# A change to a kernel

A Trainium2 kernel in Tile for eight cores. Each change is traced through the code before it is run; then its result is given, and at the end why.

## The inputs

From the reference program:

~~~python
D_MODEL = 1024
BATCH = 1
SEQ = 2048
DEPTH = 1
N_META = 16
MIX_WIDTH = 2 * D_MODEL
DN_HEAD_DIM = 128
DN_WIDTH = D_MODEL
DN_HEADS = DN_WIDTH // DN_HEAD_DIM
DN_CONV = 4
CHUNK = 64
SC_WIDTH = MIX_WIDTH - DN_WIDTH
SC_CONV = 3
EPS = 1e-6
SPLITS = (
    3 * DN_WIDTH,
    4 * DN_WIDTH,
    4 * DN_WIDTH + DN_HEADS,
    4 * DN_WIDTH + 2 * DN_HEADS,
    4 * DN_WIDTH + 2 * DN_HEADS + SC_WIDTH,
    4 * DN_WIDTH + 2 * DN_HEADS + 2 * SC_WIDTH,
    4 * DN_WIDTH + 2 * DN_HEADS + 3 * SC_WIDTH,
)
IN_COLS = 4 * DN_WIDTH + 2 * DN_HEADS + 4 * SC_WIDTH
kernel_name = "hymba_gdn_shortconv_hybrid"
_drawn_inputs = setup_float32
def setup_float32(seed: int = 0) -> dict:
    key = jax.random.key(0)
    ks = jax.random.split(key, 12)
    x = jax.random.normal(ks[0], (BATCH, SEQ, D_MODEL), jnp.float32)
    meta_tokens = jax.random.normal(ks[1], (N_META, D_MODEL), jnp.float32)
    norm_g = 1.0 + 0.02 * jax.random.normal(ks[2], (DEPTH, D_MODEL), jnp.float32)
    w_in = jax.random.normal(ks[3], (DEPTH, D_MODEL, IN_COLS), jnp.float32) * (D_MODEL ** -0.5)
    dn_conv_w = jax.random.normal(ks[4], (DEPTH, DN_CONV, 3 * DN_WIDTH), jnp.float32) * (DN_CONV ** -0.5)
    dn_A_log = jnp.log(jax.random.uniform(ks[5], (DEPTH, DN_HEADS), jnp.float32, 1.0, 16.0))
    dt = jnp.exp(jax.random.uniform(ks[6], (DEPTH, DN_HEADS), jnp.float32, np.log(1e-3), np.log(1e-1)))
    dn_dt_bias = dt + jnp.log(-jnp.expm1(-dt))
    dn_out_g = 1.0 + 0.02 * jax.random.normal(ks[7], (DEPTH, DN_HEAD_DIM), jnp.float32)
    sc_conv_w = jax.random.normal(ks[8], (DEPTH, SC_CONV, SC_WIDTH), jnp.float32) * (SC_CONV ** -0.5)
    w_out = jax.random.normal(ks[9], (DEPTH, MIX_WIDTH, D_MODEL), jnp.float32) * (MIX_WIDTH ** -0.5)
    final_g = 1.0 + 0.02 * jax.random.normal(ks[10], (D_MODEL,), jnp.float32)
    return {"x": x, "meta_tokens": meta_tokens, "norm_g": norm_g, "w_in": w_in,
            "dn_conv_w": dn_conv_w, "dn_A_log": dn_A_log, "dn_dt_bias": dn_dt_bias,
            "dn_out_g": dn_out_g, "sc_conv_w": sc_conv_w, "w_out": w_out, "final_g": final_g}
def setup_float32(seed=0):
    import zlib
    import numpy as np
    out = dict(_drawn_inputs(seed))
    spreads = {}
    factors = {'meta_tokens': 3.271, 'norm_g': 2.956, 'dn_out_g': 7.781, 'final_g': 2.921}
    for name, (base, spread) in spreads.items():
        noise = np.random.default_rng([zlib.crc32(name.encode()), seed]).standard_normal(out[name].shape)
        drawn = base * np.exp(spread * noise) if base else spread * noise
        out[name] = __import__('jax').numpy.asarray(drawn.astype(out[name].dtype))
    for name, factor in factors.items():
        out[name] = (out[name] * factor).astype(out[name].dtype)
    return out
def setup_inputs():
    return {k: jnp.asarray(v).astype(jnp.bfloat16) for k, v in setup_float32(0).items()}
~~~

## The kernel

This version passes the check below.

~~~python
import numpy as np
import ml_dtypes
import concourse.bass as bass
from concourse import mybir
BF = mybir.dt.bfloat16
F32 = mybir.dt.float32
ALU = mybir.AluOpType
ACTF = mybir.ActivationFunctionType
GROUP = [list(range(8))]
D = 1024
NM = 16
NT = 17
POS = NT * 128
EPS = 1e-6
LEVELS = (2, 4, 8, 16, 32, 64)
NEG = -1e30
def input_shard_spec():
    return {}
def _consts():
    i = np.arange(128)
    ident = np.eye(128, dtype=np.float32)
    cum = (i[:, None] <= i[None, :]).astype(np.float32)
    strict = np.where(i[None, :] > i[:, None], 0.0, NEG).astype(np.float32)
    incl = np.where(i[None, :] >= i[:, None], 0.0, NEG).astype(np.float32)
    m1t = ((i[None, :] == i[:, None] + 1) & (i[:, None] % 2 == 0)).astype(np.float32)
    lev = []
    for b in LEVELS:
        even = np.array([c for c in range(128) if (c // b) % 2 == 0])
        lev.append((i[:, None] // b == even[None, :] // b + 1).astype(np.float32))
    bf = np.concatenate([ident, strict, incl, m1t] + lev, axis=1)
    return bf.astype(ml_dtypes.bfloat16), cum
def kernel(tc, ins, outs):
    nc = tc.nc
    out = outs[0]
    V, S, P, T = nc.vector, nc.scalar, nc.gpsimd, nc.tensor
    x, w_in, w_out = ins["x"], ins["w_in"], ins["w_out"]
    pid = nc.partition_id()
    cbf, cf32 = _consts()
    cbf_d = nc.inline_tensor(cbf, name="cbf")
    cf32_d = nc.inline_tensor(cf32, name="cf32")
    def after(inst, dep):
        tc.add_manual_dep(inst.ins, dep.ins.name,
                          mybir.DependencyInfo(mybir.DependencyClass.Sync, mybir.DependencyReason.DATA), reason="order")
    with (
        tc.sbuf_pool(name="big", bufs=1) as big,
        tc.sbuf_pool(name="work", bufs=2) as work,
        tc.psum_pool(name="ps", bufs=1) as ps,
    ):
        xo = big.tile([128, 2, D], BF, name="xo")
        for i in range(2):
            nc.sync.dma_start(out=xo[:, i, :], in_=x[0, bass.ds(pid * 128 + i * 1024, 128), :])
        C = big.tile([128, cbf.shape[1]], BF, name="C")
        nc.scalar.dma_start(out=C[:], in_=cbf_d[:, :])
        pr = big.tile([24, 128], BF, name="pr")
        nc.scalar.dma_start(out=pr[0:8, :], in_=ins["norm_g"][0].rearrange("(k p) -> k p", p=128))
        xm = big.tile([NM, D], BF, name="xm")
        nc.scalar.dma_start(out=xm[:], in_=ins["meta_tokens"][:, :])
        ident = C[:, 0:128]
        strict = C[:, 128:256]
        incl = C[:, 256:384]
        m1t = C[:, 384:512]
        levm = {b: C[:, 512 + 64 * n:576 + 64 * n] for n, b in enumerate(LEVELS)}
        cw = ins["dn_conv_w"]
        for j in range(4):
            nc.sync.dma_start(
                out=pr[8 + 3 * j:11 + 3 * j, :],
                in_=cw[0, j].rearrange("(s c) -> s c", s=3)[:, bass.ds(pid * 128, 128)],
            )
        nc.sync.dma_start(out=pr[20:23, :], in_=ins["sc_conv_w"][0, :, bass.ds(pid * 128, 128)])
        nc.sync.dma_start(out=pr[23:24, :], in_=ins["dn_out_g"][:, :])
        wv = w_in[0].rearrange("(k p) c -> p k c", p=128)
        wqkv = big.tile([128, 3, 8, 128], BF, name="wqkv", tag="wqkv")
        for s in range(3):
            nc.sync.dma_start(out=wqkv[:, s], in_=wv[:, :, bass.ds(pid * 128 + s * 1024, 128)])
        cum = big.tile([128, 128], F32, name="cum")
        nc.sync.dma_start(out=cum[:], in_=cf32_d[:, :])
        hd = big.tile([128, 2], BF, name="hd")
        nc.sync.dma_start(out=hd[:, 0:1], in_=ins["dn_A_log"][0:1, bass.ds(pid, 1)].to_broadcast([128, 1]))
        nc.sync.dma_start(out=hd[:, 1:2], in_=ins["dn_dt_bias"][0:1, bass.ds(pid, 1)].to_broadcast([128, 1]))
        onesf = big.tile([128, 128], F32, name="onesf")
        V.memset(onesf[:], 1.0)
        ones1 = big.tile([128, 1], BF, name="ones1")
        V.memset(ones1[:], 1.0)
        mhalf = big.tile([128, 4], F32, name="mhalf")
        V.memset(mhalf[:], -0.5)
        eb = big.tile([128, 1], F32, name="eb")
        V.memset(eb[:], EPS)
        hm = big.tile([128, 8, 128], BF, name="hm")
        V.memset(hm[:], 0.0)
        hmine = [big.tile([128, 8, 128], BF, name=f"hmine{i}") for i in range(2)]
        hx = [big.tile([128, 8, 8, 128], BF, name=f"hx{i}", tag=f"hx{i}") for i in range(2)]
        def rsq(a):
            p, n = a.shape
            P.tensor_scalar(a, a, EPS, None, ALU.add)
            P.tensor_tensor(a, a, mhalf[0:p, 0:n], ALU.pow)
        def scaled(src, n):
            sq = work.tile([128, D], BF, name="sq", bufs=1)
            ss = work.tile([128, 1], F32, name="ss")
            S.activation(sq[:n], src, ACTF.Square, scale=1.0 / 32, accum_out=ss[:n])
            rsq(ss[:n])
            xs = work.tile([128, D], BF, name="xs", tag="xs")
            V.tensor_scalar(xs[:n], src, ss[:n], None, ALU.mult)
            return xs
        def transp(xs, n, q):
            pt = ps.tile([128, 4, 128], F32, name="pt", tag="mm", bufs=2)
            for k in range(4):
                T.matmul(pt[:, k, 0:n], lhsT=xs[:n, (4 * q + k) * 128:(4 * q + k + 1) * 128],
                         rhs=ident[0:n, 0:n], start=True, stop=True)
            return pt
        xs0 = scaled(xo[:, 0, :], 128)
        pp = ps.tile([128, 24], F32, name="pp", tag="d", bufs=4)
        T.matmul(pp[:], lhsT=pr[:], rhs=ident[0:24, 0:24], start=True, stop=True)
        prT = big.tile([128, 24], F32, name="prT")
        V.tensor_copy(prT[:, 0:20], pp[:, 0:20])
        V.tensor_scalar(prT[:, 20:23], pp[:, 20:23], 0.5, None, ALU.mult)
        V.tensor_copy(prT[:, 23:24], pp[:, 23:24])
        dog = prT[:, 23:24]
        gT = prT[:, 0:8]
        bc = []
        with tc.collective(replica_groups=GROUP, shared_outs=[hx[0][:], hx[1][:]], sems=2) as cc:
            for i in range(2):
                xs = xs0 if i == 0 else scaled(xo[:, 1, :], 128)
                for q in range(2):
                    pt = transp(xs, 128, q)
                    V.tensor_tensor(hmine[i][:, 4 * q:4 * q + 4, :], pt[:],
                                    gT[:, 4 * q:4 * q + 4].unsqueeze(2).to_broadcast([128, 4, 128]), ALU.mult)
                cc.remote_dma_broadcast_einops(
                    hx[i][:].rearrange("p r k t -> p r (k t)"), hmine[i][:].rearrange("p k t -> p (k t)"),
                    remote_sem=cc.sems[i], repeat="R p c -> S p R c")
                bc.append(cc.last_trigger)
            for i in range(2):
                cc.wait_inc(cc.sems[i], 16, acquire=[hx[i][:]])
        xs = scaled(xm[:], NM)
        for q in range(2):
            pt = transp(xs, NM, q)
            V.tensor_tensor(hm[:, 4 * q:4 * q + 4, 112:128], pt[:, :, 0:NM],
                            gT[:, 4 * q:4 * q + 4].unsqueeze(2).to_broadcast([128, 4, NM]), ALU.mult)
        def late(o, i_):
            after(nc.sync.dma_start(out=o, in_=i_), bc[0])
        wz = big.tile([128, 8, 130], BF, name="wz")
        late(wz[:, :, 0:128], wv[:, :, bass.ds(pid * 128 + 3072, 128)])
        late(wz[:, :, 128:129], wv[:, :, bass.ds(pid + 4096, 1)])
        late(wz[:, :, 129:130], wv[:, :, bass.ds(pid + 4104, 1)])
        wsc = big.tile([128, 4, 8, 128], BF, name="wsc")
        for s in (1, 2, 0, 3):
            late(wsc[:, s], wv[:, :, bass.ds(pid * 128 + 4112 + s * 1024, 128)])
        wo = big.tile([128, 16, D], BF, name="wo")
        wov = w_out[0].rearrange("(k p) c -> p k c", p=128)
        for n in range(4):
            late(wo[:, 4 * n:4 * n + 4, :], wov[:, 4 * n:4 * n + 4, :])
        fg = big.tile([128, D], BF, name="fg")
        late(fg[:], ins["final_g"][:].unsqueeze(0).to_broadcast([128, D]))
        qk = big.tile([128, 2, POS], BF, name="qk")
        vT = big.tile([128, POS], BF, name="vT")
        P.memset(qk[:, :, 0:112], 0.0)
        P.memset(vT[:, 0:112], 0.0)
        pre = [big.tile([128, 3 + NM + 2048], BF, name=f"pre{s}", tag=f"pre{s}") for s in range(3)]
        for s in range(3):
            P.memset(pre[s][:, 0:3], 0.0)
        pss = ps.tile([128, 2, NT], F32, name="pss", tag="o", bufs=1)
        def proj(w, wi, dst_ps):
            for k in range(8):
                rhs = hm[:, k, 112:128] if wi == 0 else hx[(wi - 1) // 2][:, 4 * ((wi - 1) % 2):4 * ((wi - 1) % 2) + 4, k, :]
                T.matmul(dst_ps, lhsT=w[:, k, :], rhs=rhs, start=(k == 0), stop=(k == 7))
        def span(wi):
            return (0, NM) if wi == 0 else (NM + 512 * (wi - 1), 512)
        def qkv_window(wi):
            t0, n = span(wi)
            for s in (2, 1, 0):
                pm = ps.tile([128, 512], F32, name="pm", tag="mm", bufs=2)
                proj(wqkv[:, s], wi, pm[:, 0:n])
                S.copy(pre[s][:, 3 + t0:3 + t0 + n], pm[:, 0:n])
                cv = work.tile([128, 512], BF, name="cv")
                taps = [prT[:, 8 + 3 * j + s:9 + 3 * j + s] for j in range(4)]
                src = [pre[s][:, t0 + j:t0 + j + n] for j in range(4)]
                if s == 2:
                    P.tensor_scalar(cv[:, 0:n], src[0], taps[0], None, ALU.mult)
                    for j in range(1, 4):
                        tp = work.tile([128, 512], BF, name="tp")
                        P.tensor_scalar(tp[:, 0:n], src[j], taps[j], None, ALU.mult)
                        P.tensor_tensor(cv[:, 0:n], cv[:, 0:n], tp[:, 0:n], ALU.add)
                else:
                    V.tensor_scalar(cv[:, 0:n], src[0], taps[0], None, ALU.mult)
                    for j in range(1, 4):
                        V.scalar_tensor_tensor(cv[:, 0:n], src[j], taps[j], cv[:, 0:n], ALU.mult, ALU.add)
                dst = (qk[:, s, :] if s < 2 else vT[:])[:, 112 + t0:112 + t0 + n]
                S.activation(dst, cv[:, 0:n], ACTF.Silu)
            lo, hi = (0, 128) if wi == 0 else (112 + t0, 112 + t0 + n)
            sqk = work.tile([128, 2, 512], BF, name="sqk", bufs=1)
            V.tensor_tensor(sqk[:, :, 0:hi - lo], qk[:, :, lo:hi], qk[:, :, lo:hi], ALU.mult)
            for c in range(lo // 128, hi // 128):
                for s in range(2):
                    T.matmul(pss[:, s, c:c + 1], lhsT=sqk[:, s, c * 128 - lo:(c + 1) * 128 - lo], rhs=ones1[:],
                             start=True, stop=True)
        for wi in range(5):
            qkv_window(wi)
        zs = big.tile([128, NT, 128], BF, name="zs")
        ab = big.tile([128, 2, NT], F32, name="ab")
        for g0 in range(0, NT, 3):
            cs = list(range(g0, min(NT, g0 + 3)))
            pz = ps.tile([128, 3, 130], F32, name="pz", tag="mm", bufs=2)
            for n, c in enumerate(cs):
                w, cc_ = (c - 1) // 4, (c - 1) % 4
                for k in range(8):
                    l = hm[:, k, :] if c == 0 else hx[w // 2][:, 4 * (w % 2) + cc_, k, :]
                    T.matmul(pz[:, n, :], lhsT=l, rhs=wz[:, k, :], start=(k == 0), stop=(k == 7))
            m = len(cs)
            S.activation(zs[:, g0:g0 + m, :], pz[:, 0:m, 0:128], ACTF.Silu)
            V.tensor_copy(ab[:, :, g0:g0 + m].rearrange("p s c -> p c s"), pz[:, 0:m, 128:130])
        lnr = big.tile([128, 2, NT], F32, name="lnr")
        S.activation(lnr[:], pss[:], ACTF.Ln, bias=eb[:])
        V.tensor_scalar(lnr[:, 0, :], lnr[:, 0, :], -0.5, -0.5 * float(np.log(128.0)), ALU.mult, ALU.add)
        V.tensor_scalar(lnr[:, 1, :], lnr[:, 1, :], -0.5, None, ALU.mult)
        hdf = big.tile([128, 2], F32, name="hdf")
        V.tensor_copy(hdf[:], hd[:])
        na = big.tile([128, 1], F32, name="na")
        S.activation(na[:], hdf[:, 0:1], ACTF.Exp)
        V.tensor_scalar(na[:], na[:], -1.0, None, ALU.mult)
        V.tensor_scalar(ab[:, 0, :], ab[:, 0, :], hdf[:, 1:2], None, ALU.add)
        V.tensor_scalar(ab[:, 1, :], ab[:, 1, :], -1.0, None, ALU.mult)
        sp = big.tile([128, 2, NT], F32, name="sp")
        V.scalar_tensor_tensor(sp[:], ab[:], -1.0, ab[:], ALU.mult, ALU.min)
        S.activation(sp[:], sp[:], ACTF.Exp)
        S.activation(sp[:], sp[:], ACTF.Ln, bias=1.0)
        V.scalar_tensor_tensor(sp[:], ab[:], 0.0, sp[:], ALU.max, ALU.add)
        g = big.tile([128, NT], F32, name="g")
        V.tensor_scalar(g[:], sp[:, 0, :], na[:], None, ALU.mult)
        pg = ps.tile([128, 2, NT], F32, name="pg", tag="d", bufs=4)
        T.matmul(pg[:, 0, :], lhsT=cum[:], rhs=g[:], start=True, stop=True)
        T.matmul(pg[:, 1, :], lhsT=onesf[:], rhs=g[:], start=True, stop=True)
        G = big.tile([128, 2, NT], F32, name="G")
        V.tensor_copy(G[:], pg[:])
        Gc, Gt = G[:, 0, :], G[:, 1, :]
        b1 = big.tile([128, NT], F32, name="b1")
        V.tensor_tensor(b1[:], lnr[:, 1, :], Gc, ALU.subtract)
        e = big.tile([128, 2, NT], F32, name="e")
        V.tensor_tensor(e[:, 0, :], lnr[:, 0, :], Gc, ALU.add)
        V.tensor_tensor(e[:, 1, :], lnr[:, 1, :], Gc, ALU.add)
        V.tensor_tensor(e[:, 1, :], e[:, 1, :], sp[:, 1, :], ALU.subtract)
        ehl = big.tile([128, 2, 2, NT], BF, name="ehl")
        V.tensor_copy(ehl[:, 0], e[:])
        V.tensor_tensor(ehl[:, 1], e[:], ehl[:, 0], ALU.subtract)
        tmp = big.tile([128, NT], F32, name="tmp")
        V.tensor_tensor(tmp[:], Gt, b1[:], ALU.add)
        skd = big.tile([128, NT], F32, name="skd")
        S.activation(skd[:], tmp[:], ACTF.Exp)
        beta = big.tile([128, NT], F32, name="beta")
        S.activation(beta[:], sp[:, 1, :], ACTF.Exp, scale=-1.0)
        gl = big.tile([128, NT], F32, name="gl")
        S.activation(gl[:], Gt, ACTF.Exp)
        s2 = big.tile([128, NT], F32, name="s2")
        S.activation(s2[:], e[:, 1, :], ACTF.Exp)
        V.tensor_scalar(s2[:], s2[:], -1.0, None, ALU.mult)
        mixc = [big.tile([128, 8, 128], BF, name=f"mixc{i}") for i in range(2)]
        mixd = [big.tile([128, 8, 128], BF, name=f"mixd{i}") for i in range(2)]
        ch = big.tile([128, 2 + NM + 2048], BF, name="ch", tag="pre0")
        P.memset(ch[:, 0:2], 0.0)
        def sc_window(wi):
            t0, n = span(wi)
            pc = ps.tile([128, 512], F32, name="pc", tag="mm", bufs=2)
            proj(wsc[:, 1], wi, pc[:, 0:n])
            scc = work.tile([128, 512], BF, name="scc")
            S.copy(scc[:, 0:n], pc[:, 0:n])
            ph = ps.tile([128, 512], F32, name="ph", tag="mm", bufs=2)
            proj(wsc[:, 2], wi, ph[:, 0:n])
            V.tensor_tensor(ch[:, 2 + t0:2 + t0 + n], ph[:, 0:n], scc[:, 0:n], ALU.mult)
            if wi == 0:
                return
            y = work.tile([128, 512], BF, name="y", tag="cv")
            V.tensor_scalar(y[:], ch[:, t0:t0 + n], prT[:, 20:21], None, ALU.mult)
            for j in range(1, 3):
                V.scalar_tensor_tensor(y[:], ch[:, t0 + j:t0 + j + n], prT[:, 20 + j:21 + j], y[:], ALU.mult, ALU.add)
            pb = ps.tile([128, 512], F32, name="pb", tag="mm", bufs=2)
            proj(wsc[:, 0], wi, pb[:])
            yb = work.tile([128, 512], BF, name="yb")
            V.tensor_tensor(yb[:], pb[:], y[:], ALU.mult)
            pz = ps.tile([128, 512], F32, name="pzz", tag="mm", bufs=2)
            proj(wsc[:, 3], wi, pz[:])
            th = work.tile([128, 512], BF, name="th")
            S.activation(th[:], pz[:], ACTF.Tanh, scale=0.5)
            zz = work.tile([128, 512], BF, name="zz", tag="tp")
            V.scalar_tensor_tensor(zz[:], th[:], 1.0, pz[:], ALU.add, ALU.mult)
            w = wi - 1
            P.tensor_tensor(mixc[w // 2][:, 4 * (w % 2):4 * (w % 2) + 4, :], yb[:].rearrange("p (s t) -> p s t", t=128),
                            zz[:].rearrange("p (s t) -> p s t", t=128), ALU.mult)
        yfull = {}
        for b in LEVELS:
            for par in range(2):
                yt = big.tile([128, 4, 128], BF, name=f"yf{b}_{par}")
                P.memset(yt[:], 0.0)
                yfull[b, par] = yt
        Sf = big.tile([128, 128], F32, name="Sf")
        V.memset(Sf[:], 0.0)
        Sb = None
        def dp(shape, name):
            return ps.tile(shape, F32, name=name, tag="d", bufs=4)
        class Grp:
            pass
        def st_decay(G_):
            cs, n = G_.cs, G_.n
            p0, p1, W = cs[0] * 128, (cs[-1] + 1) * 128, n * 128
            pe2 = dp([128, 4, 128], "pe2")
            for m, c in enumerate(cs):
                for t in range(2):
                    T.matmul(pe2[:, m, :], lhsT=ehl[:, t, 0, c:c + 1].to_broadcast([128, 128]), rhs=ident,
                             start=(m == 0 and t == 0), stop=(t == 1), skip_group_check=True)
            F = work.tile([128, 512], BF, name="F")
            S.activation(F[:, 0:W], pe2[:, 0:n, :].rearrange("p c t -> p (c t)"), ACTF.Exp)
            G_.qd = qd = work.tile([128, 512], BF, name="qd")
            P.tensor_tensor(qd[:, 0:W], qk[:, 0, p0:p1], F[:, 0:W], ALU.mult)
            T.matmul(pe2[:, 0:n, :], lhsT=ident, rhs=incl.unsqueeze(1).to_broadcast([128, n, 128]), start=False, stop=True,
                     skip_group_check=True)
            G_.D2 = D2 = work.tile([128, 4, 128], BF, name="D2")
            for m, c in enumerate(cs):
                S.activation(D2[:, m, :], pe2[:, m, :], ACTF.Exp, bias=b1[:, c:c + 1])
            pe1 = dp([128, 4, 128], "pe1")
            T.matmul(pe1[:, 0:n, :], lhsT=ident, rhs=strict.unsqueeze(1).to_broadcast([128, n, 128]), start=True, stop=False,
                     skip_group_check=True)
            for m, c in enumerate(cs):
                for t in range(2):
                    T.matmul(pe1[:, m, :], lhsT=ehl[:, t, 1, c:c + 1].to_broadcast([128, 128]), rhs=ident,
                             start=False, stop=(t == 1), skip_group_check=True)
            G_.D1 = D1 = work.tile([128, 4, 128], BF, name="D1")
            for m, c in enumerate(cs):
                S.activation(D1[:, m, :], pe1[:, m, :], ACTF.Exp, bias=b1[:, c:c + 1])
        def st_prod(G_):
            cs, n = G_.cs, G_.n
            G_.nT = nT = work.tile([128, 4, 128], BF, name="nT")
            G_.kq = kq = work.tile([128, 4, 2, 128], BF, name="kq")
            for h in range(0, n, 2):
                m2 = min(2, n - h)
                pk = dp([128, 2, 256], "pk")
                for m in range(h, h + m2):
                    c = cs[m]
                    T.matmul(pk[:, m - h, :], lhsT=qk[:, 1, c * 128:(c + 1) * 128], rhs=qk[:, :, c * 128:(c + 1) * 128],
                             start=True, stop=True)
                V.scalar_tensor_tensor(nT[:, h:h + m2, :], pk[:, 0:m2, 128:256], -1.0, G_.D1[:, h:h + m2, :], ALU.mult, ALU.mult)
                V.tensor_tensor(kq[:, h:h + m2, 1, :], pk[:, 0:m2, 0:128], G_.D2[:, h:h + m2, :], ALU.mult)
        def st_tok(G_):
            cs, n, kq = G_.cs, G_.n, G_.kq
            G_.vn = vn = work.tile([128, 4, 2, 128], BF, name="vn")
            for h in range(0, n, 2):
                m2 = min(2, n - h)
                pt = dp([128, 2, 256], "ptk")
                for m in range(h, h + m2):
                    c = cs[m]
                    T.matmul(pt[:, m - h, 0:128], lhsT=qk[:, 1, c * 128:(c + 1) * 128], rhs=ident, start=True, stop=True)
                    T.matmul(pt[:, m - h, 128:256], lhsT=vT[:, c * 128:(c + 1) * 128], rhs=ident, start=True, stop=True)
                    S.activation(kq[:, m, 0, :], pt[:, m - h, 0:128], ACTF.Copy, scale=skd[:, c:c + 1])
                    S.activation(vn[:, m, 1, :], pt[:, m - h, 0:128], ACTF.Copy, scale=s2[:, c:c + 1])
                    S.activation(vn[:, m, 0, :], pt[:, m - h, 128:256], ACTF.Copy, scale=beta[:, c:c + 1])
        def st_init(G_):
            n = G_.n
            G_.XX = XX = work.tile([128, 2, 4, 128], BF, name="XX")
            P.tensor_tensor(XX[:, 1, 0:n, :], G_.nT[:, 0:n, :], m1t.unsqueeze(1).to_broadcast([128, n, 128]), ALU.mult)
            P.tensor_tensor(XX[:, 1, 0:n, :], XX[:, 1, 0:n, :], ident.unsqueeze(1).to_broadcast([128, n, 128]), ALU.add)
            px = dp([128, 4, 128], "px")
            for m in range(n):
                T.matmul(px[:, m, :], lhsT=XX[:, 1, m, :], rhs=ident, start=True, stop=True)
            S.copy(XX[:, 0, 0:n, :], px[:, 0:n, :])
        def st_level(G_, b):
            n, XX, nT = G_.n, G_.XX, G_.nT
            nb = 64 // b
            Y = yfull[b, G_.gi % 2]
            vX = XX[:].rearrange("p s c (m two b) -> p s c m two b", two=2, b=b)
            vY = Y[:].rearrange("p c (m two b) -> p c m two b", two=2, b=b)
            py = dp([128, 4, 64], "py")
            for m in range(n):
                T.matmul(py[:, m, :], lhsT=nT[:, m, :], rhs=vX[:, 0, m, :, 0, :], start=True, stop=True)
            V.tensor_tensor(vY[:, 0:n, :, 0, :], py[:, 0:n, :].rearrange("p c (m b) -> p c m b", b=b),
                            levm[b].rearrange("p (m b) -> p m b", b=b).unsqueeze(1).to_broadcast([128, n, nb, b]), ALU.mult)
            pz = dp([128, 2, 4, 64], "pz2")
            for m in range(n):
                T.matmul(pz[:, 1, m, :], lhsT=Y[:, m, :], rhs=vX[:, 1, m, :, 1, :], start=True, stop=True)
            if b == 64:
                V.tensor_tensor(vX[:, 1, 0:n, 0, 1, :], pz[:, 1, 0:n, :], vX[:, 1, 0:n, 0, 1, :], ALU.add)
                return
            for m in range(n):
                T.matmul(pz[:, 0, m, :], lhsT=XX[:, 1, m, :], rhs=vY[:, m, :, 0, :], start=True, stop=True)
            a = XX[:]
            both = bass.AP(a.tensor, a.offset, [a.ap[0], [512 + b, 2], [2 * b, n * nb], [1, b]])
            src = pz[:, :, 0:n, :].rearrange("p s c (m b) -> p s (c m) b", b=b)
            V.tensor_tensor(both, src, both, ALU.add)
        def st_uw(G_):
            n, kq = G_.n, G_.kq
            G_.uw = uw = work.tile([128, 4, 2, 128], BF, name="uw")
            G_.at = at = work.tile([128, 4, 128], BF, name="at")
            G_.qe = qe = work.tile([128, 4, 128], BF, name="qe")
            for h in range(0, n, 2):
                m2 = min(2, n - h)
                pu = dp([128, 2, 256], "pu")
                for m in range(h, h + m2):
                    T.matmul(pu[:, m - h, :], lhsT=G_.XX[:, 1, m, :], rhs=G_.vn[:, m, :, :], start=True, stop=True)
                S.copy(uw[:, h:h + m2, :, :], pu[:, 0:m2, :].rearrange("p c (s d) -> p c s d", s=2))
            for h in range(0, n, 2):
                m2 = min(2, n - h)
                pa = dp([128, 2, 256], "pa")
                for m in range(h, h + m2):
                    T.matmul(pa[:, m - h, :], lhsT=uw[:, m, 1, :], rhs=kq[:, m, :, :], start=True, stop=True)
                S.copy(at[:, h:h + m2, :], pa[:, 0:m2, 0:128])
                V.tensor_tensor(qe[:, h:h + m2, :], pa[:, 0:m2, 128:256],
                                G_.qd[:, h * 128:(h + m2) * 128].rearrange("p (c d) -> p c d", d=128), ALU.add)
        def st_scan(G_):
            nonlocal Sb
            cs, n, kq, uw = G_.cs, G_.n, G_.kq, G_.uw
            po = None
            for m, c in enumerate(cs):
                if c < NT - 1:
                    pS = ps.tile([128, 128], F32, name="pS", tag="s", bufs=1)
                    T.matmul(pS[:], lhsT=kq[:, m, 0, :], rhs=uw[:, m, 0, :], start=True, stop=(c == 0))
                    if c > 0:
                        T.matmul(pS[:], lhsT=G_.at[:, m, :], rhs=Sb[:], start=False, stop=True)
                So = Sb
                if c < NT - 1:
                    Sb = work.tile([128, 128], BF, name="Sb", bufs=3)
                    V.scalar_tensor_tensor(Sb[:], Sf[:], gl[:, c:c + 1], pS[:], ALU.mult, ALU.add)
                    V.scalar_tensor_tensor(Sf[:], Sf[:], gl[:, c:c + 1], pS[:], ALU.mult, ALU.add)
                if c > 0:
                    if po is None:
                        po = ps.tile([128, 4, 128], F32, name="po", tag="o", bufs=1)
                    T.matmul(po[:, m, :], lhsT=kq[:, m, 1, :], rhs=uw[:, m, 0, :], start=True, stop=False)
                    T.matmul(po[:, m, :], lhsT=G_.qe[:, m, :], rhs=So[:], start=False, stop=True)
            G_.po = po
        def st_out(G_):
            cs, n, po = G_.cs, G_.n, G_.po
            c0 = cs[0]
            so = work.tile([128, 4], F32, name="so")
            og = work.tile([128, 4, 128], BF, name="og")
            for m in range(n):
                S.activation(og[:, m, :], po[:, m, :], ACTF.Square, scale=float(128 ** -0.5), accum_out=so[:, m:m + 1])
            rsq(so[:])
            og = work.tile([128, 4, 128], BF, name="og")
            for m, c in enumerate(cs):
                V.scalar_tensor_tensor(og[:, m, :], po[:, m, :], so[:, m:m + 1], zs[:, c, :], ALU.mult, ALU.mult)
            pot = dp([128, 4, 128], "pot")
            for m in range(n):
                T.matmul(pot[:, m, :], lhsT=og[:, m, :], rhs=ident, start=True, stop=True)
            w = (c0 - 1) // 4
            S.activation(mixd[w // 2][:, 4 * (w % 2):4 * (w % 2) + 4, :], pot[:], ACTF.Copy, scale=dog)
        mixcr = [big.tile([128, 8, 128], BF, name=f"mixcr{i}", tag=f"pre{i + 1}") for i in range(2)]
        mixdr = [big.tile([128, 8, 128], BF, name=f"mixdr{i}", tag=("wqkv", "ydr")[i]) for i in range(2)]
        fin = [big.tile([128, 8, D], BF, name=f"fin{i}", tag=f"hx{i}") for i in range(2)]
        def exchange(dst, src):
            with tc.collective(replica_groups=GROUP, shared_outs=[dst[:]], sems=1) as cc:
                cc.remote_dma_broadcast_einops(dst[:], src[:], remote_sem=cc.sems[0], rearrange="R p S c -> S p R c")
                cc.wait_inc(cc.sems[0], 16, acquire=[dst[:]])
        def out_proj(i):
            hf = work.tile([128, D], F32, name="hf", bufs=1)
            pws = [ps.tile([128, 512], F32, name="pw", tag="mm", bufs=2) for _ in range(2)]
            for s, mr in ((1, mixcr[i]), (0, mixdr[i])):
                for q in range(2):
                    for r in range(8):
                        T.matmul(pws[q][:], lhsT=mr[:, r, :], rhs=wo[:, s * 8 + r, q * 512:(q + 1) * 512],
                                 start=(s == 1 and r == 0), stop=(s == 0 and r == 7))
            for q in range(2):
                V.tensor_tensor(hf[:, q * 512:(q + 1) * 512], pws[q][:], xo[:, i, q * 512:(q + 1) * 512], ALU.add)
            sq = work.tile([128, D], BF, name="sq", bufs=1)
            ss = work.tile([128, 1], F32, name="ss")
            S.activation(sq[:], hf[:], ACTF.Square, scale=1.0 / 32, accum_out=ss[:])
            rsq(ss[:])
            of = work.tile([128, D], BF, name="of", tag="xs")
            V.scalar_tensor_tensor(of[:], hf[:], ss[:], fg[:], ALU.mult, ALU.mult)
            with tc.collective(replica_groups=GROUP, shared_outs=[fin[i][:]], sems=1) as cc:
                cc.remote_dma_broadcast_einops(fin[i][:], of[:], remote_sem=cc.sems[0], repeat="R p c -> S p R c")
                cc.wait_inc(cc.sems[0], 16, acquire=[fin[i][:]])
            nc.sync.dma_start(out=out[0, i * 1024:(i + 1) * 1024, :].rearrange("(r p) c -> p r c", p=128), in_=fin[i][:])
        def run(groups, fillers):
            gs = []
            for gi, cs in groups:
                o = Grp()
                o.gi, o.cs, o.n = gi, cs, len(cs)
                gs.append(o)
            for f in (st_decay, st_prod, st_tok, st_init):
                for o in gs:
                    f(o)
            for b in LEVELS:
                for o in gs:
                    st_level(o, b)
            for o in gs:
                st_uw(o)
            for o in gs:
                st_scan(o)
                if o.cs[0] > 0:
                    st_out(o)
        run([(0, [0])], [])
        sc_window(0)
        for i in range(2):
            run([(1 + 2 * i, list(range(1 + 8 * i, 5 + 8 * i))), (2 + 2 * i, list(range(5 + 8 * i, 9 + 8 * i)))], [])
            sc_window(1 + 2 * i)
            sc_window(2 + 2 * i)
            exchange(mixcr[i], mixc[i])
            exchange(mixdr[i], mixd[i])
            out_proj(i)
~~~

## The check

Each version is built for the chip and then run in the instruction-level simulator with its race detector on. The run must end, and the outputs must be finite and agree with the reference within bounds. A version can fail by a data race, a semaphore race, a deadlock, NaN or inf, wrong values, a read of memory that it has not written, or a refusal by the build. The simulator fills memory that was never written with NaN and refuses most reads of bytes that still belong to an earlier tile. Tile gives a tile its slot at its first write; tiles of one tag take their slots in the order in which the code first writes them, while other ready work may be reordered; a deadlock over slots is found when the kernel is built.

## Change 1, to the kernel above

~~~diff
--- before.py
+++ after.py
@@ -85,9 +85,9 @@
         V.memset(mhalf[:], -0.5)
         eb = big.tile([128, 1], F32, name="eb")
         V.memset(eb[:], EPS)
-        hm = big.tile([128, 8, 128], BF, name="hm")
+        hm = big.tile([128, 8, 128], BF, name="hm", tag="hm")
         V.memset(hm[:], 0.0)
-        hmine = [big.tile([128, 8, 128], BF, name=f"hmine{i}") for i in range(2)]
+        hmine = [big.tile([128, 8, 128], BF, name=f"hmine{i}", tag=f"hmine{i}") for i in range(2)]
         hx = [big.tile([128, 8, 8, 128], BF, name=f"hx{i}", tag=f"hx{i}") for i in range(2)]
         def rsq(a):
             p, n = a.shape
@@ -159,9 +159,14 @@
             P.memset(pre[s][:, 0:3], 0.0)
         pss = ps.tile([128, 2, NT], F32, name="pss", tag="o", bufs=1)
         def proj(w, wi, dst_ps):
+            for _ in gproj(w, wi, dst_ps):
+                pass
+        def gproj(w, wi, dst_ps):
             for k in range(8):
                 rhs = hm[:, k, 112:128] if wi == 0 else hx[(wi - 1) // 2][:, 4 * ((wi - 1) % 2):4 * ((wi - 1) % 2) + 4, k, :]
                 T.matmul(dst_ps, lhsT=w[:, k, :], rhs=rhs, start=(k == 0), stop=(k == 7))
+                if wi:
+                    yield
         def span(wi):
             return (0, NM) if wi == 0 else (NM + 512 * (wi - 1), 512)
         def qkv_window(wi):
@@ -170,30 +175,30 @@
                 pm = ps.tile([128, 512], F32, name="pm", tag="mm", bufs=2)
                 proj(wqkv[:, s], wi, pm[:, 0:n])
                 S.copy(pre[s][:, 3 + t0:3 + t0 + n], pm[:, 0:n])
-                cv = work.tile([128, 512], BF, name="cv")
+                cv = work.tile([128, 512], BF, name="cv", tag="cv", bufs=3)
                 taps = [prT[:, 8 + 3 * j + s:9 + 3 * j + s] for j in range(4)]
-                src = [pre[s][:, t0 + j:t0 + j + n] for j in range(4)]
-                if s == 2:
-                    P.tensor_scalar(cv[:, 0:n], src[0], taps[0], None, ALU.mult)
-                    for j in range(1, 4):
-                        tp = work.tile([128, 512], BF, name="tp")
-                        P.tensor_scalar(tp[:, 0:n], src[j], taps[j], None, ALU.mult)
-                        P.tensor_tensor(cv[:, 0:n], cv[:, 0:n], tp[:, 0:n], ALU.add)
-                else:
-                    V.tensor_scalar(cv[:, 0:n], src[0], taps[0], None, ALU.mult)
-                    for j in range(1, 4):
-                        V.scalar_tensor_tensor(cv[:, 0:n], src[j], taps[j], cv[:, 0:n], ALU.mult, ALU.add)
+                S.activation(cv[:, 0:n], pm[:, 0:n], ACTF.Copy, scale=taps[3])
+                for j in range(3):
+                    V.scalar_tensor_tensor(cv[:, 0:n], pre[s][:, t0 + j:t0 + j + n], taps[j], cv[:, 0:n], ALU.mult, ALU.add)
                 dst = (qk[:, s, :] if s < 2 else vT[:])[:, 112 + t0:112 + t0 + n]
                 S.activation(dst, cv[:, 0:n], ACTF.Silu)
             lo, hi = (0, 128) if wi == 0 else (112 + t0, 112 + t0 + n)
-            sqk = work.tile([128, 2, 512], BF, name="sqk", bufs=1)
+            sqk = work.tile([128, 2, 512], BF, name="sqk", tag="xs")
             V.tensor_tensor(sqk[:, :, 0:hi - lo], qk[:, :, lo:hi], qk[:, :, lo:hi], ALU.mult)
+            return sqk, lo, hi
+        def ssq(args):
+            sqk, lo, hi = args
             for c in range(lo // 128, hi // 128):
                 for s in range(2):
                     T.matmul(pss[:, s, c:c + 1], lhsT=sqk[:, s, c * 128 - lo:(c + 1) * 128 - lo], rhs=ones1[:],
                              start=True, stop=True)
+        ms = tc.manual_schedule(engines={mybir.EngineType.PE})
+        ms.__enter__()
+        pend = []
         for wi in range(5):
-            qkv_window(wi)
+            pend.append(qkv_window(wi))
+            if wi >= 2:
+                ssq(pend.pop(0))
         zs = big.tile([128, NT, 128], BF, name="zs")
         ab = big.tile([128, 2, NT], F32, name="ab")
         for g0 in range(0, NT, 3):
@@ -207,6 +212,87 @@
             m = len(cs)
             S.activation(zs[:, g0:g0 + m, :], pz[:, 0:m, 0:128], ACTF.Silu)
             V.tensor_copy(ab[:, :, g0:g0 + m].rearrange("p s c -> p c s"), pz[:, 0:m, 128:130])
+        while pend:
+            ssq(pend.pop(0))
+        mixc = [big.tile([128, 8, 128], BF, name=f"mixc{i}") for i in range(2)]
+        mixd = [big.tile([128, 8, 128], BF, name=f"mixd{i}") for i in range(2)]
+        ch = big.tile([128, 2 + NM + 2048], BF, name="ch", tag="pre0")
+        P.memset(ch[:, 0:2], 0.0)
+        def sc_window(wi):
+            t0, n = span(wi)
+            pc = ps.tile([128, 512], F32, name="pc", tag="mm", bufs=2)
+            yield from gproj(wsc[:, 1], wi, pc[:, 0:n])
+            scc = work.tile([128, 512], BF, name="scc", tag="cv", bufs=3)
+            S.copy(scc[:, 0:n], pc[:, 0:n])
+            ph = ps.tile([128, 512], F32, name="ph", tag="mm", bufs=2)
+            yield from gproj(wsc[:, 2], wi, ph[:, 0:n])
+            V.tensor_tensor(ch[:, 2 + t0:2 + t0 + n], ph[:, 0:n], scc[:, 0:n], ALU.mult)
+            if wi == 0:
+                return
+            y = work.tile([128, 512], BF, name="y", tag="cv", bufs=3)
+            V.tensor_scalar(y[:], ch[:, t0:t0 + n], prT[:, 20:21], None, ALU.mult)
+            for j in range(1, 3):
+                V.scalar_tensor_tensor(y[:], ch[:, t0 + j:t0 + j + n], prT[:, 20 + j:21 + j], y[:], ALU.mult, ALU.add)
+            pb = ps.tile([128, 512], F32, name="pb", tag="mm", bufs=2)
+            yield from gproj(wsc[:, 0], wi, pb[:])
+            yb = y
+            V.tensor_tensor(yb[:], pb[:], y[:], ALU.mult)
+            pz = ps.tile([128, 512], F32, name="pzz", tag="mm", bufs=2)
+            yield from gproj(wsc[:, 3], wi, pz[:])
+            th = work.tile([128, 512], BF, name="th")
+            S.activation(th[:], pz[:], ACTF.Tanh, scale=0.5)
+            zz = th
+            V.scalar_tensor_tensor(zz[:], th[:], 1.0, pz[:], ALU.add, ALU.mult)
+            w = wi - 1
+            P.tensor_tensor(mixc[w // 2][:, 4 * (w % 2):4 * (w % 2) + 4, :], yb[:].rearrange("p (s t) -> p s t", t=128),
+                            zz[:].rearrange("p (s t) -> p s t", t=128), ALU.mult)
+        def fillers():
+            for wi in range(5):
+                yield from sc_window(wi)
+                if wi in (2, 4):
+                    exchange(mixcr[wi // 2 - 1], mixc[wi // 2 - 1])
+            for i in range(2):
+                yield from out_sc(i)
+                done.append(i)
+        done = []
+        mixcr = [big.tile([128, 8, 128], BF, name=f"mixcr{i}", tag=f"hmine{i}") for i in range(2)]
+        mixdr = [big.tile([128, 8, 128], BF, name=f"mixdr{i}", tag=("wqkv", "hm")[i]) for i in range(2)]
+        fin = [big.tile([128, 8, D], BF, name=f"fin{i}", tag=f"hx{i}") for i in range(2)]
+        hf = [big.tile([128, D], F32, name=f"hf{i}", tag=f"pre{i + 1}") for i in range(2)]
+        def exchange(dst, src):
+            with tc.collective(replica_groups=GROUP, shared_outs=[dst[:]], sems=1) as cc:
+                cc.remote_dma_broadcast_einops(dst[:], src[:], remote_sem=cc.sems[0], rearrange="R p S c -> S p R c")
+                cc.wait_inc(cc.sems[0], 16, acquire=[dst[:]])
+        def out_half(mr, s, q):
+            pw = ps.tile([128, 512], F32, name="pw", tag="mm", bufs=2)
+            for r in range(8):
+                T.matmul(pw[:], lhsT=mr[:, r, :], rhs=wo[:, s * 8 + r, q * 512:(q + 1) * 512],
+                         start=(r == 0), stop=(r == 7))
+                yield
+            return pw
+        def out_sc(i):
+            for q in range(2):
+                pw = yield from out_half(mixcr[i], 1, q)
+                V.tensor_tensor(hf[i][:, q * 512:(q + 1) * 512], pw[:], xo[:, i, q * 512:(q + 1) * 512], ALU.add)
+        def out_dn(i):
+            h = hf[i]
+            for q in range(2):
+                pw = yield from out_half(mixdr[i], 0, q)
+                V.tensor_tensor(h[:, q * 512:(q + 1) * 512], pw[:], h[:, q * 512:(q + 1) * 512], ALU.add)
+            sq = work.tile([128, D], BF, name="sq", bufs=1)
+            ss = work.tile([128, 1], F32, name="ss")
+            S.activation(sq[:], h[:], ACTF.Square, scale=1.0 / 32, accum_out=ss[:])
+            rsq(ss[:])
+            of = work.tile([128, D], BF, name="of", tag="xs")
+            V.scalar_tensor_tensor(of[:], h[:], ss[:], fg[:], ALU.mult, ALU.mult)
+            with tc.collective(replica_groups=GROUP, shared_outs=[fin[i][:]], sems=1) as cc:
+                cc.remote_dma_broadcast_einops(fin[i][:], of[:], remote_sem=cc.sems[0], repeat="R p c -> S p R c")
+                cc.wait_inc(cc.sems[0], 16, acquire=[fin[i][:]])
+            nc.sync.dma_start(out=out[0, i * 1024:(i + 1) * 1024, :].rearrange("(r p) c -> p r c", p=128), in_=fin[i][:])
+        FL = fillers()
+        def fill(k):
+            for _ in range(k):
+                next(FL, None)
         lnr = big.tile([128, 2, NT], F32, name="lnr")
         S.activation(lnr[:], pss[:], ACTF.Ln, bias=eb[:])
         V.tensor_scalar(lnr[:, 0, :], lnr[:, 0, :], -0.5, -0.5 * float(np.log(128.0)), ALU.mult, ALU.add)
@@ -223,6 +309,7 @@
         S.activation(sp[:], sp[:], ACTF.Exp)
         S.activation(sp[:], sp[:], ACTF.Ln, bias=1.0)
         V.scalar_tensor_tensor(sp[:], ab[:], 0.0, sp[:], ALU.max, ALU.add)
+        fill(24)
         g = big.tile([128, NT], F32, name="g")
         V.tensor_scalar(g[:], sp[:, 0, :], na[:], None, ALU.mult)
         pg = ps.tile([128, 2, NT], F32, name="pg", tag="d", bufs=4)
@@ -251,38 +338,6 @@
         s2 = big.tile([128, NT], F32, name="s2")
         S.activation(s2[:], e[:, 1, :], ACTF.Exp)
         V.tensor_scalar(s2[:], s2[:], -1.0, None, ALU.mult)
-        mixc = [big.tile([128, 8, 128], BF, name=f"mixc{i}") for i in range(2)]
-        mixd = [big.tile([128, 8, 128], BF, name=f"mixd{i}") for i in range(2)]
-        ch = big.tile([128, 2 + NM + 2048], BF, name="ch", tag="pre0")
-        P.memset(ch[:, 0:2], 0.0)
-        def sc_window(wi):
-            t0, n = span(wi)
-            pc = ps.tile([128, 512], F32, name="pc", tag="mm", bufs=2)
-            proj(wsc[:, 1], wi, pc[:, 0:n])
-            scc = work.tile([128, 512], BF, name="scc")
-            S.copy(scc[:, 0:n], pc[:, 0:n])
-            ph = ps.tile([128, 512], F32, name="ph", tag="mm", bufs=2)
-            proj(wsc[:, 2], wi, ph[:, 0:n])
-            V.tensor_tensor(ch[:, 2 + t0:2 + t0 + n], ph[:, 0:n], scc[:, 0:n], ALU.mult)
-            if wi == 0:
-                return
-            y = work.tile([128, 512], BF, name="y", tag="cv")
-            V.tensor_scalar(y[:], ch[:, t0:t0 + n], prT[:, 20:21], None, ALU.mult)
-            for j in range(1, 3):
-                V.scalar_tensor_tensor(y[:], ch[:, t0 + j:t0 + j + n], prT[:, 20 + j:21 + j], y[:], ALU.mult, ALU.add)
-            pb = ps.tile([128, 512], F32, name="pb", tag="mm", bufs=2)
-            proj(wsc[:, 0], wi, pb[:])
-            yb = work.tile([128, 512], BF, name="yb")
-            V.tensor_tensor(yb[:], pb[:], y[:], ALU.mult)
-            pz = ps.tile([128, 512], F32, name="pzz", tag="mm", bufs=2)
-            proj(wsc[:, 3], wi, pz[:])
-            th = work.tile([128, 512], BF, name="th")
-            S.activation(th[:], pz[:], ACTF.Tanh, scale=0.5)
-            zz = work.tile([128, 512], BF, name="zz", tag="tp")
-            V.scalar_tensor_tensor(zz[:], th[:], 1.0, pz[:], ALU.add, ALU.mult)
-            w = wi - 1
-            P.tensor_tensor(mixc[w // 2][:, 4 * (w % 2):4 * (w % 2) + 4, :], yb[:].rearrange("p (s t) -> p s t", t=128),
-                            zz[:].rearrange("p (s t) -> p s t", t=128), ALU.mult)
         yfull = {}
         for b in LEVELS:
             for par in range(2):
@@ -295,7 +350,11 @@
         def dp(shape, name):
             return ps.tile(shape, F32, name=name, tag="d", bufs=4)
         class Grp:
-            pass
+            def t(self, name):
+                return name if self.n > 1 else name + "_0"
+            @property
+            def b(self):
+                return 4 if self.n > 1 else 1
         def st_decay(G_):
             cs, n = G_.cs, G_.n
             p0, p1, W = cs[0] * 128, (cs[-1] + 1) * 128, n * 128
@@ -304,13 +363,13 @@
                 for t in range(2):
                     T.matmul(pe2[:, m, :], lhsT=ehl[:, t, 0, c:c + 1].to_broadcast([128, 128]), rhs=ident,
                              start=(m == 0 and t == 0), stop=(t == 1), skip_group_check=True)
-            F = work.tile([128, 512], BF, name="F")
+            F = work.tile([128, W], BF, name="F", tag=G_.t("F"), bufs=G_.b)
             S.activation(F[:, 0:W], pe2[:, 0:n, :].rearrange("p c t -> p (c t)"), ACTF.Exp)
-            G_.qd = qd = work.tile([128, 512], BF, name="qd")
+            G_.qd = qd = F
             P.tensor_tensor(qd[:, 0:W], qk[:, 0, p0:p1], F[:, 0:W], ALU.mult)
             T.matmul(pe2[:, 0:n, :], lhsT=ident, rhs=incl.unsqueeze(1).to_broadcast([128, n, 128]), start=False, stop=True,
                      skip_group_check=True)
-            G_.D2 = D2 = work.tile([128, 4, 128], BF, name="D2")
+            G_.D2 = D2 = work.tile([128, n, 128], BF, name="D2", tag=G_.t("D2"), bufs=G_.b)
             for m, c in enumerate(cs):
                 S.activation(D2[:, m, :], pe2[:, m, :], ACTF.Exp, bias=b1[:, c:c + 1])
             pe1 = dp([128, 4, 128], "pe1")
@@ -320,13 +379,13 @@
                 for t in range(2):
                     T.matmul(pe1[:, m, :], lhsT=ehl[:, t, 1, c:c + 1].to_broadcast([128, 128]), rhs=ident,
                              start=False, stop=(t == 1), skip_group_check=True)
-            G_.D1 = D1 = work.tile([128, 4, 128], BF, name="D1")
+            G_.D1 = D1 = work.tile([128, n, 128], BF, name="D1", tag=G_.t("D1"), bufs=G_.b)
             for m, c in enumerate(cs):
                 S.activation(D1[:, m, :], pe1[:, m, :], ACTF.Exp, bias=b1[:, c:c + 1])
         def st_prod(G_):
             cs, n = G_.cs, G_.n
-            G_.nT = nT = work.tile([128, 4, 128], BF, name="nT")
-            G_.kq = kq = work.tile([128, 4, 2, 128], BF, name="kq")
+            G_.nT = nT = work.tile([128, n, 128], BF, name="nT", tag=G_.t("nT"), bufs=G_.b)
+            G_.kq = kq = work.tile([128, n, 2, 128], BF, name="kq", tag=G_.t("kq"), bufs=G_.b)
             for h in range(0, n, 2):
                 m2 = min(2, n - h)
                 pk = dp([128, 2, 256], "pk")
@@ -338,7 +397,7 @@
                 V.tensor_tensor(kq[:, h:h + m2, 1, :], pk[:, 0:m2, 0:128], G_.D2[:, h:h + m2, :], ALU.mult)
         def st_tok(G_):
             cs, n, kq = G_.cs, G_.n, G_.kq
-            G_.vn = vn = work.tile([128, 4, 2, 128], BF, name="vn")
+            G_.vn = vn = work.tile([128, n, 2, 128], BF, name="vn", tag=G_.t("vn"), bufs=G_.b)
             for h in range(0, n, 2):
                 m2 = min(2, n - h)
                 pt = dp([128, 2, 256], "ptk")
@@ -351,7 +410,7 @@
                     S.activation(vn[:, m, 0, :], pt[:, m - h, 128:256], ACTF.Copy, scale=beta[:, c:c + 1])
         def st_init(G_):
             n = G_.n
-            G_.XX = XX = work.tile([128, 2, 4, 128], BF, name="XX")
+            G_.XX = XX = work.tile([128, 2, n, 128], BF, name="XX", tag=G_.t("XX"), bufs=G_.b + 1)
             P.tensor_tensor(XX[:, 1, 0:n, :], G_.nT[:, 0:n, :], m1t.unsqueeze(1).to_broadcast([128, n, 128]), ALU.mult)
             P.tensor_tensor(XX[:, 1, 0:n, :], XX[:, 1, 0:n, :], ident.unsqueeze(1).to_broadcast([128, n, 128]), ALU.add)
             px = dp([128, 4, 128], "px")
@@ -378,14 +437,14 @@
             for m in range(n):
                 T.matmul(pz[:, 0, m, :], lhsT=XX[:, 1, m, :], rhs=vY[:, m, :, 0, :], start=True, stop=True)
             a = XX[:]
-            both = bass.AP(a.tensor, a.offset, [a.ap[0], [512 + b, 2], [2 * b, n * nb], [1, b]])
+            both = bass.AP(a.tensor, a.offset, [a.ap[0], [n * 128 + b, 2], [2 * b, n * nb], [1, b]])
             src = pz[:, :, 0:n, :].rearrange("p s c (m b) -> p s (c m) b", b=b)
             V.tensor_tensor(both, src, both, ALU.add)
         def st_uw(G_):
             n, kq = G_.n, G_.kq
-            G_.uw = uw = work.tile([128, 4, 2, 128], BF, name="uw")
-            G_.at = at = work.tile([128, 4, 128], BF, name="at")
-            G_.qe = qe = work.tile([128, 4, 128], BF, name="qe")
+            G_.uw = uw = work.tile([128, n, 2, 128], BF, name="uw", tag=G_.t("XX"), bufs=G_.b + 1)
+            G_.at = at = work.tile([128, n, 128], BF, name="at", tag=G_.t("D1"), bufs=G_.b)
+            G_.qe = qe = work.tile([128, n, 128], BF, name="qe", tag=G_.t("D2"), bufs=G_.b)
             for h in range(0, n, 2):
                 m2 = min(2, n - h)
                 pu = dp([128, 2, 256], "pu")
@@ -411,6 +470,7 @@
                     if c > 0:
                         T.matmul(pS[:], lhsT=G_.at[:, m, :], rhs=Sb[:], start=False, stop=True)
                 So = Sb
+                fill(1)
                 if c < NT - 1:
                     Sb = work.tile([128, 128], BF, name="Sb", bufs=3)
                     V.scalar_tensor_tensor(Sb[:], Sf[:], gl[:, c:c + 1], pS[:], ALU.mult, ALU.add)
@@ -437,57 +497,38 @@
                 T.matmul(pot[:, m, :], lhsT=og[:, m, :], rhs=ident, start=True, stop=True)
             w = (c0 - 1) // 4
             S.activation(mixd[w // 2][:, 4 * (w % 2):4 * (w % 2) + 4, :], pot[:], ACTF.Copy, scale=dog)
-        mixcr = [big.tile([128, 8, 128], BF, name=f"mixcr{i}", tag=f"pre{i + 1}") for i in range(2)]
-        mixdr = [big.tile([128, 8, 128], BF, name=f"mixdr{i}", tag=("wqkv", "ydr")[i]) for i in range(2)]
-        fin = [big.tile([128, 8, D], BF, name=f"fin{i}", tag=f"hx{i}") for i in range(2)]
-        def exchange(dst, src):
-            with tc.collective(replica_groups=GROUP, shared_outs=[dst[:]], sems=1) as cc:
-                cc.remote_dma_broadcast_einops(dst[:], src[:], remote_sem=cc.sems[0], rearrange="R p S c -> S p R c")
-                cc.wait_inc(cc.sems[0], 16, acquire=[dst[:]])
-        def out_proj(i):
-            hf = work.tile([128, D], F32, name="hf", bufs=1)
-            pws = [ps.tile([128, 512], F32, name="pw", tag="mm", bufs=2) for _ in range(2)]
-            for s, mr in ((1, mixcr[i]), (0, mixdr[i])):
-                for q in range(2):
-                    for r in range(8):
-                        T.matmul(pws[q][:], lhsT=mr[:, r, :], rhs=wo[:, s * 8 + r, q * 512:(q + 1) * 512],
-                                 start=(s == 1 and r == 0), stop=(s == 0 and r == 7))
-            for q in range(2):
-                V.tensor_tensor(hf[:, q * 512:(q + 1) * 512], pws[q][:], xo[:, i, q * 512:(q + 1) * 512], ALU.add)
-            sq = work.tile([128, D], BF, name="sq", bufs=1)
-            ss = work.tile([128, 1], F32, name="ss")
-            S.activation(sq[:], hf[:], ACTF.Square, scale=1.0 / 32, accum_out=ss[:])
-            rsq(ss[:])
-            of = work.tile([128, D], BF, name="of", tag="xs")
-            V.scalar_tensor_tensor(of[:], hf[:], ss[:], fg[:], ALU.mult, ALU.mult)
-            with tc.collective(replica_groups=GROUP, shared_outs=[fin[i][:]], sems=1) as cc:
-                cc.remote_dma_broadcast_einops(fin[i][:], of[:], remote_sem=cc.sems[0], repeat="R p c -> S p R c")
-                cc.wait_inc(cc.sems[0], 16, acquire=[fin[i][:]])
-            nc.sync.dma_start(out=out[0, i * 1024:(i + 1) * 1024, :].rearrange("(r p) c -> p r c", p=128), in_=fin[i][:])
-        def run(groups, fillers):
-            gs = []
-            for gi, cs in groups:
-                o = Grp()
-                o.gi, o.cs, o.n = gi, cs, len(cs)
-                gs.append(o)
-            for f in (st_decay, st_prod, st_tok, st_init):
-                for o in gs:
-                    f(o)
-            for b in LEVELS:
-                for o in gs:
-                    st_level(o, b)
+        def mk(gi, cs):
+            o = Grp()
+            o.gi, o.cs, o.n = gi, cs, len(cs)
+            return o
+        fill(8)
+        g0 = mk(0, [0])
+        gs = [mk(1 + i, list(range(1 + 4 * i, 5 + 4 * i))) for i in range(4)]
+        for f in (st_decay, st_prod, st_tok, st_init):
+            f(g0)
             for o in gs:
-                st_uw(o)
+                f(o)
+        for b in LEVELS:
+            st_level(g0, b)
             for o in gs:
-                st_scan(o)
-                if o.cs[0] > 0:
-                    st_out(o)
-        run([(0, [0])], [])
-        sc_window(0)
-        for i in range(2):
-            run([(1 + 2 * i, list(range(1 + 8 * i, 5 + 8 * i))), (2 + 2 * i, list(range(5 + 8 * i, 9 + 8 * i)))], [])
-            sc_window(1 + 2 * i)
-            sc_window(2 + 2 * i)
-            exchange(mixcr[i], mixc[i])
-            exchange(mixdr[i], mixd[i])
-            out_proj(i)
+                st_level(o, b)
+                fill(3)
+        for o in [g0] + gs:
+            st_uw(o)
+            fill(1)
+        st_scan(g0)
+        for n, o in enumerate(gs):
+            st_scan(o)
+            st_out(o)
+            if n == 1:
+                exchange(mixdr[0], mixd[0])
+            if n == 2:
+                while 0 not in done:
+                    fill(1)
+                for _ in out_dn(0):
+                    pass
+        fill(1000)
+        exchange(mixdr[1], mixd[1])
+        for _ in out_dn(1):
+            pass
+        ms.__exit__(None, None, None)
~~~

### Trace

1. Hunks, in order.
 - `hm` and `hmine{i}` get tags of their own.
 - `proj` wraps a generator `gproj`, which yields after each matmul when `wi` is nonzero.
 - `qkv_window`: the last tap comes from PSUM through ScalarE; `cv` has 3 buffers; `sqk` moves to tag `xs`; the sums of squares go to `ssq`, delayed by two windows; `manual_schedule` on PE opens.
 - `mixc`, `mixd`, `ch` and `sc_window` move up; `yb = y`, `zz = th`.
 - New: `out_half`, `out_sc`, `out_dn`, `fill`. `mixcr` takes tags `hmine{i}`, `mixdr` takes `wqkv`/`hm`, `hf` takes `pre1`/`pre2`.
 - Group tiles are sized by `n`, with tags `X` (4 buffers) and `X_0` (1); `uw` shares `XX` (5), `at` shares `D1`, `qe` shares `D2`, and `qd` is `F`.
 - `both` uses `n * 128 + b`.
 - The driver runs all four groups stage by stage, with fills between.

2. Convolution. `pre[s]` holds token t at column 3+t, so the old `src[3] = pre[s][:, t0+3:...]` is exactly `pm`. The new start `S.activation(cv, pm, Copy, scale=taps[3])` followed by j = 0..2 gives the same four taps. ScalarE may read PSUM, and a `[128,1]` fp32 scale is a per-partition operand. The arithmetic is equal up to rounding.

3. Does the delayed `ssq` starve tag `xs` (2 slots)? `[128,2,512]` bf16 is 2048 bytes, as is `xs`. At wi=2 three `sqk` exist: `sqk2` needs `sqk0` released, and `ssq(0)` comes on PE after the wi=2 projections. Those projections need only `mm` slots, freed by `S.copy` and the `cv` activation, and neither reads `sqk2`. So PE reaches `ssq(0)`, then VectorE writes `sqk2`. At wi=4, `ssq(2)` frees the slot for nothing later than `of`; `sqk4` takes `sqk1`'s or `sqk2`'s slot by the same argument. `while pend` runs `ssq(3)` and `ssq(4)` before `lnr` reads all of `pss`: columns 0, 1–4, ..., 13–16 are all written. No cycle here.

4. Generators by count. Window 0 yields nothing; windows 1–4 yield 32 each (128); `out_sc` yields 16 each. `fill(24)` stops after k=7 of `pb` in window 1, before its reader is emitted. Of the PSUM slots only an `mm` slot is held, and the following PE work (`pg`, groups) does not use tag `mm`. `fill(8)` finishes the matmuls of `pzz`. Levels give 6·4·3 = 72, `st_uw` 5, scans 1+4+4+4: 122 by the end of the n=2 scan. Window 4 is still open, so the `while 0 not in done` loop completes it, exchanges `mixcr[1]` and runs `out_sc(0)`.

5. What is open when `out_dn(0)` starts? `done.append(0)` happens inside a `next` that runs on into `out_sc(1)`, whose `pw` has taken one `mm` slot and whose r=1..7 are later on PE. `out_dn(0)` takes the other slot for q=0. Where does q=1 go? A strict rotation would give it the slot held by `out_sc(1)`, and PE order would then be circular. The scheduler, however, allocates slots from a free pool; q=0's slot becomes free after its VectorE add, which needs no later PE work. q=1 takes that one. The paused accumulation sits in its own bank, so the other `start=True` does not clear its bits: the Trainium skill's PSUM page limits the zero region to one 2 KiB bank.

6. Slots of the groups. Four groups are live at once: `F`, `D1`, `D2`, `nT`, `kq`, `vn` have 4 slots each. `XX` has 5: `uw1` takes the fifth, `uw2` follows XX1's release after `pu` of group 1, `uw3` XX2, `uw4` XX3. `at` needs a `D1`, last read in `st_prod`; `qe` a `D2`, likewise. The single chunk has `XX_0` with 2: `XX` and `uw`. No stall is circular.

7. Strides. `XX` is `[128,2,n,128]`, so one step of s is n·128; adding b moves from even blocks to odd: `n * 128 + b`. For n=4 that is the old 512+b; for n=1, 128+b. Chunk step 128 = nb·2b, so (c m) merges at any n. The end is inside the tile: for n=1, b=2, the last element is 130+124+1 = 255.

8. `qd = F` in place: GpSimd reads `qk` and `F` in SBUF, same indices. `kq` at n=1 uses h=0, m2=1. `yfull[b, gi % 2]` is shared by groups 0, 2, 4; only even blocks `0:n` are written each time and odd blocks stay zero. Reuse is ordered by tracked reads of `Y`.

9. Retagged memory written by peers. `mixcr[i]` lands in `hmine[i]`: its tile read is the broadcast, and the slot is released only after its accessors, before `shared_outs` may be written. `mixdr[0]` follows `wqkv`, last read in window 4 of qkv; `mixdr[1]` follows `hm`, last read by `sc_window(0)`. `fin[0]` follows `hx[0]`, read last by window 2, emitted long before. `hf` is 4096 bytes in a 4134-byte `pre` slot. `mixd[0]` is complete after n=1, when it is exchanged.

10. In `sc_window`, `ch` columns 0–1 are memset, 2–17 come from window 0, and window 1 reads from 16 on. `y`, `scc` share `cv` with 3 slots; in-place `yb` and `zz` read at the index written. Every exchange is at the same point of the same program, and each sender depends only on earlier PE work.

11. Space, padded to 32 bytes per partition. Big: `xo` through `eb` 15488; `hm`, `hmine`, `hx` to 54400; `prT`, `wz`, `wsc`, `wo`, `fg` to 99584; `qk`, `vT`, `pre` (3·4160) to 125120; `zs` and small vectors to 131168; `mixc`/`mixd` 139360; `yfull` 151648; `Sf` 152160. Work: `sq`, `ss`, `xs`, `cv`, `th` 11328; `F`, `D1`, `D2`, `nT` 17408; `kq`, `vn` 17408; `XX` 11264; `Sb`, `so`, `og` 2880; together 60288. Total 212448, against about 212,800 (the about 208 KiB that the Trainium skill's SBUF page gives as usable): about 400 bytes remain. PSUM: 2+4+1+1 = 8 banks.

12. Weighing: no fault is certain. The riskiest new accesses are `pw` for q=1 in `out_dn(0)`, closed by allocation from free slots, and the sum with about 400 bytes to spare. The forecast is a pass, with space or a slot cycle as the remaining doubts.

Verdict before the run: it passes the check (chance of passing: 75 in 100).

### Result

The version passed the check.

## Why change 1 passed

A near version read memory that it had not written, or went out of bounds:

~~~text
concourse.bass_interp.WorkerFailure: Worker process crashed during simulation: 1 (exit code 1), 2 (exit code 1), 3 (exit code 1), 4 (exit code 1), 5 (exit code 1), 6 (exit code 1), 7 (exit code 1), 8 (exit code 1)
Worker 1 raised RuntimeError: Attempt to read data for sbuf tensor hf0_699 (id: 74) accessed memory that's potentially conflicting with
- pre1_239 (line 157, id: 39)
(The other workers' errors are in this exception's `raised`, and on stderr.)
~~~

From that version to this one:

~~~diff
--- before.py
+++ after.py
@@ -254,4 +254,6 @@
             for i in range(2):
                 yield from out_sc(i)
+                done.append(i)
+        done = []
         mixcr = [big.tile([128, 8, 128], BF, name=f"mixcr{i}", tag=f"hmine{i}") for i in range(2)]
         mixdr = [big.tile([128, 8, 128], BF, name=f"mixdr{i}", tag=("wqkv", "hm")[i]) for i in range(2)]
@@ -511,5 +513,5 @@
             for o in gs:
                 st_level(o, b)
-                fill(2)
+                fill(3)
         for o in [g0] + gs:
             st_uw(o)
@@ -522,4 +524,6 @@
                 exchange(mixdr[0], mixd[0])
             if n == 2:
+                while 0 not in done:
+                    fill(1)
                 for _ in out_dn(0):
                     pass
~~~

The place most easily broken is the add in `out_dn`, `V.tensor_tensor(h[:, q * 512:(q + 1) * 512], pw[:], h[:, q * 512:(q + 1) * 512], ALU.add)`. It reads `hf[i]`, which only `out_sc(i)` fills first, and `out_sc` is reached only by advancing the filler generator.

The four windows yield 4·32 = 128 times and `out_sc(0)` 16 times, so the 145th `next` is the first to pass `done.append(i)`. After the n=2 scan the calls made are 24+8+72+5+13 = 122, still inside window 4. `while 0 not in done:` supplies the remaining 23 before `out_dn(0)` is emitted.

The near version had `fill(2)` and no loop: 24+8+48+5+13 = 98 calls. There `out_dn(0)` came before any write of `hf0`. The bytes of its slot, tag `pre1`, still belonged to the earlier tile, and the message names exactly that pair: a read of `hf0_699` conflicting with `pre1_239`. Raising the fill to 3 alone would also fall short, since 122 is below 145 (not run).

The deciding rules are the check's stated ones: a tile gets its slot at its first write, and most reads of bytes that still belong to an earlier tile are refused.

On a chip. No chip run of this version is shown, and a pass in the simulator leaves that open.

The trace in hindsight. The forecast was right. Step 4 decided it: its 122 calls against 128 window yields, with the loop completing `out_sc(0)`, recount correctly.

Step 3 is false in "`ssq(2)` frees the slot for nothing later than `of`" and "`sqk4` takes `sqk1`'s or `sqk2`'s slot". With two `xs` slots, `sqk3` already holds `sqk1`'s, so `sqk4` needs `sqk2`'s, and `ssq(2)` frees it. No cycle follows: the wi=4 projections, earlier on PE, do not depend on `sqk4`.

Step 5 rested on allocation from free slots, a builder behaviour; the build settles that door. The total of 212448 bytes in step 11 recounts, and the build settles the space doubt.

To carry over. When work is moved into a generator advanced by counted fills, add up the calls made before each consumer is emitted and compare them with the yields before its producer. If the count falls short, look for a loop that drains the generator to that point.
